# A change to a kernel

A Trainium2 kernel in raw Bass. Each change is traced through the code before it is run; then its result is given, and at the end why.

## The inputs

From the reference program:

~~~python
D_MODEL = 1024
BATCH = 1
SEQ = 256
DEPTH = 2
CHUNK = 64
EPS = 1e-6
CONV_CH = D_MODEL // 2
CONV_WIDTH = 31
GLA_HEADS = 4
GLA_DK = D_MODEL // 16
GLA_DV = D_MODEL // 8
GLA_GATE_RANK = 16
GLA_GATE_TAU = 16.0
FOX_HEADS = 16
FOX_HD = D_MODEL // FOX_HEADS
Q_BLOCK = 128
PEER_HEADS = 8
PEER_NKEYS = 128
PEER_N = PEER_NKEYS * PEER_NKEYS
PEER_QDIM = 256
PEER_TOPK = 16
PEER_TOKEN_BLOCK = 128
EVEN_IN = 2 * CONV_CH + 2 * GLA_HEADS * GLA_DK + 2 * GLA_HEADS * GLA_DV + GLA_GATE_RANK
ODD_IN = 3 * FOX_HEADS * FOX_HD + FOX_HEADS
DEPTH_2 = 1
N_Q_HEADS = 8
N_KV_HEADS = 2
HEAD_DIM = 64
Q_GROUP = N_Q_HEADS // N_KV_HEADS
ATT_WIDTH = N_Q_HEADS * HEAD_DIM
KV_WIDTH = N_KV_HEADS * HEAD_DIM
WINDOW = 128
ATT_BLOCK = 128
SGU_WIDTH = D_MODEL // 2
SGU_GROUPS = 8
SGU_GROUP_DIM = SGU_WIDTH // SGU_GROUPS
SGU_CHUNK = 128
N_BRANCHES = 2
IN_WIDTH = ATT_WIDTH + 2 * KV_WIDTH + 2 * SGU_WIDTH + N_BRANCHES * D_MODEL
D_FF = 256 * ((8 * D_MODEL // 3 + 255) // 256)
def setup_inputs(seed=0):
    out = dict(first_inputs(seed))
    for name, value in second_inputs(seed + 1).items():
        if name != "x":
            out[name + "_2"] = value
    return out
def setup_inputs(seed=0):
    import zlib
    import numpy as np
    out = dict(_drawn_inputs(seed))
    spreads = {}
    factors = {'ev_conv_ln_b': 4.533,
     'ev_gate_b': 2.918,
     'od_q_norm_g': 4.445,
     'od_k_norm_g': 4.658,
     'ffn_norm': 3.79,
     'q_norm_2': 8.0,
     'k_norm_2': 8.0,
     'sinks_2': 115.264,
     'sgu_norm_2': 5.371,
     'conv_b_2': 4.786,
     'b_s_2': 3.157,
     'ffn_norm_2': 2.836}
    for name, (base, spread) in spreads.items():
        noise = np.random.default_rng([zlib.crc32(name.encode()), seed]).standard_normal(out[name].shape)
        drawn = base * np.exp(spread * noise) if base else spread * noise
        out[name] = jnp.asarray(drawn.astype(out[name].dtype))
    for name, factor in factors.items():
        out[name] = (out[name] * factor).astype(out[name].dtype)
    return out
~~~

## The kernel

This version passes the check below. Parts that the changes do not touch are left out, as marked.

~~~python
from contextlib import ExitStack
import numpy as np
import concourse.bass as bass
from concourse import mybir
F32 = mybir.dt.float32
F32R = mybir.dt.float32r
BF16 = mybir.dt.bfloat16
F16 = mybir.dt.float16
I32 = mybir.dt.int32
U16 = mybir.dt.uint16
U32 = mybir.dt.uint32
ALU = mybir.AluOpType
ACT = mybir.ActivationFunctionType
AX = mybir.AxisListType
P = 128
T = 256
TB = T // P
D = 1024
KC = D // P
# ... lines 20 to 22 left out
RING = 3
BODY = 6
# ... lines 25 to 35 left out
FH, HD = 16, 64
PH, NK, TOPK = 8, 128, 16
NEG_BIG = -3.0e38
QH, KVH, GROUP = 8, 2, 4
SG, SGD = 8, 64
# ... lines 41 to 47 stand in the diff
    ctx = ExitStack()
    with ctx:
        def sb(name, shape, dt=F32):
# ... lines 51 to 53 left out
        bank = [ctx.enter_context(nc.psum_tensor(f"bank{i}", [P, 512], F32)) for i in range(8)]
# ... lines 55 to 61 left out
        one = sb("one", [P, 1])
# ... lines 63 to 67 left out
        qk_gain = sb("qk_gain", [P, 4])
# ... lines 69 to 102 left out
        def b3(ap, n):
            return ap.rearrange("p (a b) -> p a b", a=n)
        xv, sqv = b3(xT[:, :], KC), b3(sq, KC)
        x_both = b3(x_parts[:, :], KC)
        xh, xl = x_both[:, :, 0:T], x_both[:, :, T:2 * T]
# ... lines 108 to 138 left out
        o_qk, o_sq = carve(16 * T), carve(16 * T)
        o_n = o_sq
        o_v = carve(TB * D)
        o_z = [carve(T) for _ in range(6)]
        fx_tab = carve(FH * 3 * P)
# ... lines 144 to 146 left out
        fx_y = carve(TB * D)
# ... lines 148 to 153 left out
        s_qk, s_sq, s_n = carve(6 * T), carve(6 * T), carve(6 * T)
# ... lines 155 to 184 left out
        rows_dram = nc.dram_tensor("rows_dram", (FH, T), F32).ap()
        names = """gains_loaded ev_raw ev_squares ev_turned ev_tokens ev_blank ev_tables_loaded tables_loaded keys_loaded od_tables_loaded sb_tables_loaded stored
# ... lines 187 to 198 left out
            sb_sq sb_sum sb_log sb_root sb_qk_ready sgu_mean sgu_log gate_open sgu_root sgu_v_ready sgu_w_ready
# ... lines 200 to 202 left out
        x_quarter = [sem(f"x_quarter{i}") for i in range(4)]
        POOL, DVE, WHOLE = range(3)
        HALF = NK // 2
# ... lines 206 to 213 stand in the diff
                ("sb_in_c", "sb_in", 24, POOL), ("sb_ab", "sb_ab", 8, POOL), ("sb_out", "sb_out", 8, POOL),
                ("up", "up", 4, (POOL, DVE)), ("up_b", "up", 2 * FC - 4, DVE), ("down", "down", FC, DVE)]
        starts, maker = {}, []
        for name, _, count, who in RUNS:
            starts[name] = len(maker)
            maker += [who[j % 2] if isinstance(who, tuple) else who for j in range(count)]
# ... lines 220 to 228 left out
        def unit_bank(u):
            return bank[u % UNITS]
# ... lines 231 to 245 left out
        def _(sp):
            def load(src, k):
                dst = ring[:, k % RING, :]
                sp.dma_start(b3(dst, 2) if len(src.shape) == 3 else dst, src).then_inc(slot_loaded[k % RING], 16)
            def stream(name, array, count):
                k0, at = starts[name], 0
# ... lines 252 to 257 stand in the diff
                    return a[array][j]
                while (array, at) in loaded:
                    at += 1
                loaded.update((array, at + j) for j in range(count))
                done = 0
                while done < min(RING, count):
                    if k0 + done >= RING:
                        sp.wait_ge(*low_bits(k0 + done - RING))
                    load(piece(at + done), k0 + done)
                    if k0 + done == 0:
# ... lines 268 to 274 stand in the diff
                            sp.wait_ge(*low_bits(k0 + j, i))
                            load(a[array][bass.ds(i * BODY + (at + done + j), 1)].rearrange("o p n -> (o p) n"), k0 + done + j)
                    done += BODY * loops
                for j in range(done, count):
# ... lines 279 to 301 left out
        def _(pool):
# ... lines 303 to 324 left out
            def low(k, i=0, w=0):
                pool.wait_ge(g["w_hi_done"], i * BODY + highs_up_to(k))
                pool.tensor_tensor(w_lo[:, k % RING, :], ring[:, k % RING, :], w_hi[:, k % RING, :].bitcast(F32),
                                   ALU.subtract).then_inc(g["lo_pool"], 1)
# ... lines 329 to 338 left out
            def lows(name, first, end):
                k0 = starts[name] + first
                loops = (end - first) // BODY
                if loops > 1:
                    with pool.Fori(0, loops) as i:
                        for j in range(BODY):
                            if maker[k0 + j] == POOL:
                                low(k0 + j, i)
                else:
                    loops = 0
                for j in range(BODY * loops, end - first):
                    if maker[k0 + j] == POOL:
                        low(k0 + j)
            pool.memset(e_at, 0.0).then_inc(g["ev_blank"], 1)
            for layer in range(2):
                lows(f"wq{layer}", 0, 16)
                pool.wait_ge(g["x_lo_done"], (4, 16)[layer])
# ... lines 356 to 364 left out
                            quadruple(layer, groups * half + 3 + q, i)
                    for m in range(3 + 3 * loops, groups):
                        quadruple(layer, groups * half + m)
# ... lines 368 to 374 stand in the diff
                        step(pool.affine_select(out=tab[:, :, dst], in_=tab[:, :, src], compare_op=ALU.is_ge, fill=-1e30,
# ... lines 376 to 381 stand in the diff
                    lows("sb_in", 0, RING)
                    pool.wait_ge(g["x_ready"], 4 * 4)
# ... lines 384 to 406 left out
        def _(act):
# ... lines 408 to 410 left out
            def high(k, i=0):
# ... lines 412 to 415 left out
                if last >= 0:
                    act.wait_ge(g["pieces_used"], i * BODY + (last + 1))
                A(w_hi[:, k % RING, :], ring[:, k % RING, :], ACT.Copy).then_inc(g["w_hi_done"], 1)
            def highs(to):
                while nh[0] < min(to, total_pieces):
                    if maker[nh[0]] != WHOLE:
                        high(nh[0])
                    nh[0] += 1
            def split(src, ready):
                if n[0]:
                    act.wait_ge(g["pieces_used"], n[0])
                for j in range(4):
                    ready(j)
                    A(xh[:, 2 * j:2 * j + 2, :], b3(src[:, j * 512:(j + 1) * 512], 2), ACT.Copy).then_inc(g["x_hi_done"], 1)
            def raw_norm(k, each, units):
                def square(j):
                    act.wait_ge(g["x_ready"], 4 * (k - 1) + j + 1)
                    A(sq[:, j * 512:(j + 1) * 512], xT[:, j * 512:(j + 1) * 512], ACT.Square).then_inc(g["norm_squared"], 1)
                def raw(j):
# ... lines 435 to 441 left out
                act.wait_ge(g["pieces_used"], n[0])
# ... lines 443 to 454 left out
                A(bank[4][:, T:2 * T], rr, ACT.Copy).then_inc(g["root_spread"], 1)
# ... lines 456 to 458 left out
                for j in range(4):
# ... lines 460 to 462 left out
                    else:
                        act.wait_ge(g["pieces_used"], n[0])
                    A(xh[:, 2 * j:2 * j + 2, :], b3(h32[:, j * 512:(j + 1) * 512], 2), ACT.Copy).then_inc(g["x_hi_done"], 1)
                highs(n[0] + 2)
                if k != G_FFN2:
                    act.wait_ge(g["units_out"], u[0])
            def roots(pairs, count, log, done, value, sums_ready=None):
                for k, (dst, sums) in enumerate(pairs):
                    if sums_ready:
                        act.wait_ge(g[sums_ready], value + k + 1)
                    A(dst, sums, ACT.Ln, bias=eps[:, 0:1], scale=1.0 / count).then_inc(g[log], 1)
                if sums_ready:
                    highs(n[0] + 3)
                for k, (dst, _) in enumerate(pairs):
                    act.wait_ge(g[log], value + k + 1)
                    A(dst, dst, ACT.Exp, scale=-0.5).then_inc(g[done], 1)
            def unit(outs, func=ACT.Copy, pieces=2, scale=1.0, view=None):
                n[0] += pieces
                highs(n[0] + 2)
                act.wait_ge(g["pieces_used"], n[0])
                src = unit_bank(u[0])[:, 0:pieces * T]
                if view:
                    src = view(src)
                A(outs, src, func, scale=scale).then_inc(g["units_out"], 1)
                u[0] += 1
            def token_major(dst, width, j):
                return dst.rearrange("p (b n) -> p b n", b=TB)[:, :, j * T:(j + 1) * T]
            def unit_loop(units, dst_of, func=ACT.Copy):
                loops = units // UNITS
                highs(n[0] + 2)
                if func != ACT.Copy:
                    nc.scalar.preload_act_table(func)
                if loops:
                    with act.Fori(0, loops) as i:
                        for q in range(UNITS):
                            for j in range(2):
                                high(n[0] + 2 * q + 2 + j, i)
                            act.wait_ge(g["pieces_used"], i * BODY + (n[0] + 2 * q + 2))
                            A(dst_of(i, q), unit_bank(u[0] + q)[:, :], func).then_inc(g["units_out"], 1)
                n[0] += BODY * loops
                nh[0] += BODY * loops
                u[0] += UNITS * loops
                for q in range(units % UNITS):
                    unit(dst_of(loops, q), func)
# ... lines 507 to 596 left out
            def experts(layer):
                raw_norm(1 + 2 * layer, layer == 1, 8)
                for s in range(8):
                    act.wait_ge(g["key_scored"], 8 * layer + s + 1)
                    A(sco[:, s * 512:(s + 1) * 512], bank[4 + s % 4][:, :], ACT.Copy).then_inc(g["scores_out"], 1)
                def gelu(s, i=0):
                    act.wait_ge(g["summed"], i * BODY + (NK * layer + 2 * s + 2))
                    v = big[:, bass.ds(i * BODY * T + s * 512, 512)]
                    A(v, v, ACT.Gelu).then_inc(g["units_out"], 1)
                def second_half(p, i=0):
                    act.wait_ge(g["pieces_used"], i * BODY + (of_u[layer] + p + 1))
                    A(half_at(p), expert_bank(p)[:, T:2 * T],
                      ACT.Copy).then_inc(g["copied"], 1)
# ... lines 610 to 645 left out
                def v_chunk(k, i=0):
                    A(xh[:, (first_v + k) % RING, :], big[:, bass.ds(i * BODY * T + k * T, T)], ACT.Copy).then_inc(g["ax_hi"], 1)
# ... lines 648 to 671 left out
            def attention(p, filler):
                def exps(h):
                    S, PR, sm = p["s"][h % 2], p["p"][h % 2], p["small"][:, (h % 2) * 8:(h % 2) * 8 + 8]
                    act.wait_ge(g["at_masked"], p["base"] + h + 1)
                    A(PR[:, 0:P], S[:, 0:P], ACT.Exp, bias=sm[:, 0:1], accum_out=sm[:, 2:3])
                    A(PR[:, P:3 * P], S[:, P:3 * P], ACT.Exp, bias=sm[:, 1:2], accum_out=sm[:, 3:4])
                    last = A(sm[:, 4:6], sm[:, 0:2], ACT.Exp, bias=sinks[:, h:h + 1])
                    last.then_inc(g["at_exped"], 1)
                exps(0)
                for h in range(p["heads"]):
# ... lines 682 to 688 left out
                    A(p["pt"][h % 2], bank[6][:, 0:3 * P], ACT.Copy).then_inc(g["at_pt"], 1)
                    if h % 2:
                        act.wait_ge(g["at_mixed"], c + 1)
                        A(p["y"][:, h // 2, :], bank[7][:, 0:T], ACT.Copy).then_inc(g["at_y"], 1)
            def fox():
                def exps(h):
                    S, PR, top = fx_s[h % 4], fx_p[h % 4], fx_max[:, (h % 4) * 2:(h % 4) * 2 + 2]
                    act.wait_ge(g["fox_masked"], h + 1)
                    A(PR[:, 0:P], S[:, 0:P], ACT.Exp, bias=top[:, 0:1], scale=-1.0, accum_out=fox_sum(fx_sum, h, 0))
                    A(PR[:, P:3 * P], S[:, P:3 * P], ACT.Exp, bias=top[:, 1:2], scale=-1.0,
                      accum_out=fox_sum(fx_sum, h, 1)).then_inc(g["fox_exped"], 1)
                def turned_out(h):
                    act.wait_ge(g["fox_turned"], h + 1)
                    A(fx_pt[h % 4], bank[h % 4][:, 0:3 * P], ACT.Copy).then_inc(g["fox_pt_act"], 1)
                def high_half(half):
                    for j in range(2):
# ... lines 705 to 744 stand in the diff
            raw_norm(G_MIX2, False, 3)
            unit(s_v, pieces=1)
            act.wait_ge(g["units_out"], u[0])
            for s in range(3):
                A(s_sq[:, s * 512:(s + 1) * 512], s_qk[:, s * 512:(s + 1) * 512], ACT.Square).then_inc(g["sb_sq"], 1)
# ... lines 750 to 768 left out
            act.wait_ge(g["units_out"], u[0])
# ... lines 770 to 779 left out
            def half_out(m, j, i=0):
                act.wait_ge(g["pieces_used"], i * BODY + (n[0] + 2 * m + j + 1))
                if m >= 5:
                    act.wait_ge(g["ff_in"], i * BODY + (2 * (m - 5) + j + 1))
                A(f_half[(2 * m + j) % BODY], bank[f_bank[m % 3][j]][:, T:2 * T], ACT.Copy).then_inc(g["ff_half"], 1)
            def last_tap(m, i=0):
                if m < 2:
                    act.wait_ge(g["units_out"], u[0] + m + 1)
# ... lines 788 to 819 left out
            def down_chunk(k, i=0):
                A(xh[:, (first_down + k) % RING, :], f_act[:, bass.ds(i * BODY * T + k * T, T)], ACT.Copy).then_inc(g["ax_hi"], 1)
# ... lines 822 to 848 left out
        def _(dve):
# ... lines 850 to 857 left out
            xs, ax = [0], [0]
            def low_pair(src, j):
                dve.wait_ge(g["x_hi_done"], 4 * xs[0] + j + 1)
                c = slice(2 * j, 2 * j + 2)
                V.tensor_tensor(xl[:, c, :], b3(src, KC)[:, c, :], xh[:, c, :].bitcast(F32), ALU.subtract).then_inc(g["x_lo_done"], 1)
# ... lines 863 to 866 left out
            def low(k, i=0):
                dve.wait_ge(g["w_hi_done"], i * BODY + highs_up_to(k))
                V.tensor_tensor(w_lo[:, k % RING, :], ring[:, k % RING, :], w_hi[:, k % RING, :].bitcast(F32),
                                ALU.subtract).then_inc(g["lo_dve"], 1)
# ... lines 871 to 980 left out
            V.tensor_tensor(e_glr, unit_bank(0)[:, 0:T], rr, ALU.mult).then_inc(g["units_out"], 1)
# ... lines 982 to 1148 left out
            def top16(vals, idx, src, groups, width, every, keep_up):
                done = [0]
# ... lines 1151 to 1170 left out
            def experts(layer):
# ... lines 1172 to 1175 left out
                def keep_up(to=None):
                    to = added[0] + 1 if to is None else to
# ... lines 1178 to 1189 left out
                for tb in range(TB):
# ... lines 1191 to 1223 left out
                    V.tensor_tensor(slot3[:, (2 * TB + tb) * P:(2 * TB + tb + 1) * P].rearrange("p (h k) -> p h k", h=PH),
                                    cvv, cvv[:, :, 0:1].to_broadcast([P, PH, 16]), ALU.subtract).then_inc(g["gate_shifted"], 1)
# ... lines 1226 to 1282 left out
                with dve.Fori(0, groups // 3) as i:
                    for q in range(3):
# ... lines 1285 to 1287 left out
                        if q == 0:
                            dve.wait_ge(g["units_out"], u[0] - 32)
# ... lines 1290 to 1302 left out
                src = lambda k, i: big[:, bass.ds(i * BODY * T + k * T, T)]
# ... lines 1304 to 1311 left out
                dve.wait_ge(g["units_out"], u[0])
# ... lines 1313 to 1321 left out
                low(k0 + HALF - 1)
                chunk(k0, HALF - 1, src)
                ax[0] += HALF
                accumulated(f"v{layer}b", HALF, lambda k, i: src(HALF + k, i))
# ... lines 1326 to 1332 stand in the diff
                step(V.tensor_scalar(o_z[3], o_z[0], 0.0, None, ALU.min))
                settle()
                dve.wait_ge(g["od_z_log"], 1)
                step(V.tensor_tensor(o_z[4], o_z[2], o_z[3], ALU.subtract))
                settle()
                step(V.memset(o_z[0], 1.0))
                settle()
                V.tensor_tensor_scan(o_z[5], o_z[0], o_z[4], 0.0, ALU.mult, ALU.add).then_inc(g["od_bias_ready"], 1)
            def fox():
                def mask(h):
                    S, top = fx_s[h % 4], fx_max[:, (h % 4) * 2:(h % 4) * 2 + 2]
                    tab = fx_tab[:, h * 3 * P:(h + 1) * 3 * P]
                    dve.wait_ge(g["fox_score"], h + 1)
                    for b, cols in enumerate((slice(0, P), slice(P, 3 * P))):
                        last = V.tensor_tensor_reduce(S[:, cols], bank[h % 4][:, cols], tab[:, cols], -1.0, -NEG_BIG,
                                                      ALU.add, ALU.min, top[:, b:b + 1])
                    last.then_inc(g["fox_masked"], 1)
                def turned_out(h):
                    dve.wait_ge(g["fox_turned"], h + 1)
                    V.tensor_copy(fx_pt[h % 4], bank[h % 4][:, 0:3 * P]).then_inc(g["fox_pt_dve"], 1)
                def scale_half(half):
                    dve.wait_ge(g["fox_mixed"], 8 * half + 8)
# ... lines 1355 to 1364 stand in the diff
                        c = slice(2 * j, 2 * j + 2)
# ... lines 1366 to 1387 stand in the diff
                    if h < p["heads"]:
                        c = p["base"] + h
                        S, sm = p["s"][h % 2], p["small"][:, (h % 2) * 8:(h % 2) * 8 + 8]
# ... lines 1391 to 1396 left out
                        first = V.tensor_reduce(sm[:, 0:1], S[:, 0:P], AX.X, ALU.max, negate=True)
# ... lines 1398 to 1412 left out
            o_out = lambda s: b3(o_qk[:, s * 512:(s + 1) * 512], 2)
            raw_norm(G_OD, False, [("low", 2), ("low", 3), ("root", 0), ("h", 0), (o_out, 0), ("low", 4), ("low", 5), (o_out, 1), ("low", 6),
                                   ("split", 0), ("split", 1), ("split", 2), ("split", 3), (o_out, 2)])
# ... lines 1416 to 1426 stand in the diff
            n[0] += 25
            residual(8, True)
            experts(1)
            s_out = lambda s: b3(s_qk[:, s * 512:(s + 1) * 512], 2)
            raw_norm(G_MIX2, False, [("low", 3), ("root", 0), ("h", 0), (s_out, 0), ("low", 4), ("low", 5), (s_out, 1),
# ... lines 1432 to 1434 left out
            dve.wait_ge(g["units_out"], u[0] + 6)
            for tb in range(TB):
                v = s_gv[:, tb * 512:(tb + 1) * 512]
# ... lines 1438 to 1444 stand in the diff
                V.scalar_tensor_tensor(s_vn[:, tb * 512:(tb + 1) * 512], s_gv[:, tb * 512:(tb + 1) * 512],
                                       s_small[:, 6 + tb:7 + tb], s_norm, ALU.mult, ALU.mult).then_inc(g["sgu_v_ready"], 1)
# ... lines 1447 to 1453 left out
            dve.wait_ge(g["units_out"], u[0] + 8)
# ... lines 1455 to 1458 left out
            dve.wait_ge(g["units_out"], u[0])
            n[0] += 31
            gates = s_gate.rearrange("p (b c t) -> p b c t", b=2, c=KC)
            for c in range(KC):
                dve.wait_ge(g["pieces_used"], n[0] + c + 1)
# ... lines 1464 to 1545 left out
        def _(pe):
# ... lines 1547 to 1551 left out
            def raw_units(k, each, units):
# ... lines 1553 to 1559 left out
                def released(dst, w, ready):
                    hi, lo, low_ready = w
                    low_ready()
                    for c in range(KC):
                        rows = slice(c * P, (c + 1) * P)
# ... lines 1565 to 1572 left out
                for s in range(units):
# ... lines 1574 to 1577 left out
                    if u[0] >= UNITS:
                        pe.wait_ge(g["units_out"], u[0] - UNITS + 1)
                    for j in range(2):
# ... lines 1581 to 1583 left out
                        else:
                            last = features(dst, w, (wait("raw_hi"), wait("raw_lo")) if s == j == 0 else None)
                        last.then_inc(g["pieces_used"], 1)
# ... lines 1587 to 1590 left out
            xs, ax, sums = [0], [0], [0]
# ... lines 1592 to 1595 left out
            def weights_in_turn(at, i):
                k = n[0] + at
                pe.wait_ge(g["w_hi_done"], i * BODY + highs_up_to(k))
                return w_hi[:, k % RING, :], w_lo[:, k % RING, :], lambda: pe.wait_ge(*low_bits(k, i))
            def next_split():
                base = 4 * xs[0]
                xs[0] += 1
                def wait(half):
                    return lambda c: None if c % 2 else pe.wait_ge(g[half], base + c // 2 + 1)
                return wait("x_hi_done"), wait("x_lo_done")
            def features(dst, w, ready=None):
                hi, lo, low_ready = w
                rows = [slice(c * P, (c + 1) * P) for c in range(KC)]
                if ready:
                    low_ready()
                for c in range(KC):
                    if ready:
                        ready[0](c)
                    mm(dst, hi[:, rows[c]], xh[:, c, :], start=(c == 0), stop=False)
                    if ready:
                        mm(dst, lo[:, rows[c]], xh[:, c, :], start=False, stop=False)
                    else:
                        mm(dst, hi[:, rows[c]], xl[:, c, :], start=False, stop=False)
                if not ready:
                    low_ready()
                for c in range(KC):
                    if ready:
                        ready[1](c)
                        last = mm(dst, hi[:, rows[c]], xl[:, c, :], start=False, stop=(c == KC - 1))
                    else:
                        last = mm(dst, lo[:, rows[c]], xh[:, c, :], start=False, stop=(c == KC - 1))
                return last
            def tokens(dst, w, ready=None):
                hi, lo, low_ready = w
                low_ready()
                for b in range(TB):
                    for c in range(KC):
                        rows, t = slice(c * P, (c + 1) * P), slice(b * P, (b + 1) * P)
                        mm(dst[:, t], xh[:, c, t], hi[:, rows], start=(c == 0), stop=False)
# ... lines 1635 to 1647 stand in the diff
                            mm(dst, xh[:, 4 * j + c, t], hi[:, cols], start=first, stop=False, skip_group_check=True)
# ... lines 1649 to 1655 stand in the diff
                    last.then_inc(g["pieces_used"], 1)
                n[0] += 2
                u[0] += 1
            def unit(make, pieces=2, at=0, q=0, i=0, ready=None):
                if u[0] + q >= UNITS:
                    pe.wait_ge(g["units_out"], i * UNITS + (u[0] + q - UNITS + 1))
                for j in range(pieces):
                    w = weights_in_turn(at + j, i)
                    make(unit_bank(u[0] + q)[:, j * T:(j + 1) * T], w, ready if j == 0 else None).then_inc(g["pieces_used"], 1)
            def one_unit(make, pieces=2, ready=None):
                unit(make, pieces, ready=ready)
                n[0] += pieces
                u[0] += 1
            def unit_loop(units):
                loops = units // UNITS
                if loops:
                    with pe.Fori(0, loops) as i:
                        for q in range(UNITS):
                            unit(features, 2, 2 * q, q, i)
                n[0] += BODY * loops
                u[0] += UNITS * loops
                for q in range(units % UNITS):
                    one_unit(features)
            def wide(dst, k, i=0, ready=None, freeing=False):
                pe.wait_ge(g["w_hi_done"], i * BODY + highs_up_to(k))
                hi, lo = w_hi[:, k % RING, :], w_lo[:, k % RING, :]
                rows = [slice(c * P, (c + 1) * P) for c in range(KC)]
# ... lines 1683 to 1706 left out
                last.then_inc(g["pieces_used"], 1)
# ... lines 1708 to 1721 left out
            def add_to_stream():
                ready = next_split()
                for j in range(8):
                    w = weights_in_turn(0, 0)
                    features(bank[4 + j // 2][:, (j % 2) * T:(j % 2 + 1) * T], w, ready if j == 0 else None).then_inc(g["pieces_used"], 1)
                    n[0] += 1
            def clear_banks():
                any_finite = ident[:, :].bitcast(BF16)
                for j in range(4):
                    for half in range(2):
                        mm(bank[4 + j][:, half * T:(half + 1) * T], zeros[:, :], any_finite, start=(half == 0), stop=False,
                           skip_group_check=True)
            def accumulate(count, spread=None, final=True, peeled=0):
                def piece(at, i=0, final=False):
                    hi, lo = weights(at, i)
# ... lines 1737 to 1745 left out
                    last.then_inc(g["pieces_used"], 1)
# ... lines 1747 to 1813 left out
            def level(at, lv):
# ... lines 1815 to 1822 left out
                for f in range(2):
                    for b in range(TB):
                        for r in range(2):
                            rows = slice(64 * r, 64 * r + 64)
# ... lines 1827 to 1861 left out
            for c, dst in ((0, bank[7][:, 0:256]), (2, bank[7][:, 256:512]), (1, bank[6][:, 0:256])):
                for h in range(GH):
                    rows = slice(64 * (c % 2), 64 * (c % 2) + 64)
# ... lines 1865 to 1873 left out
            def outputs(r):
                rows = slice(64 * r, 64 * r + 64)
# ... lines 1876 to 1894 left out
            for j in range(8):
# ... lines 1896 to 1908 left out
                last.then_inc(g["pieces_used"], 1)
# ... lines 1910 to 1921 left out
            def experts(layer):
                raw_units(1 + 2 * layer, layer == 1, 8)
                pe.wait_ge(g["units_out"], u[0])
# ... lines 1925 to 1933 left out
                ready = next_split()
# ... lines 1935 to 1980 left out
            def attention(p, filler):
                def score(h):
                    c = p["base"] + h
                    rows = slice(64 * (h % 2), 64 * (h % 2) + 64)
# ... lines 1985 to 2011 left out
                    mm(dst, p["v"](0, h), PT[:, 0:T], start=True, stop=False)
                    mm(dst[:, P:T], p["v"](1, h), PT[:, T:3 * P], start=False, stop=True).then_inc(g["at_mixed"], 1)
# ... lines 2014 to 2020 stand in the diff
                    for lo, b, keys in ((0, 0, P), (P, 1, 2 * P)):
                        for h in (2 * j, 2 * j + 1):
                            at = 64 * (h % 2)
                            last = mm(bank[h % 4][:, lo:lo + keys], qk[at:at + 64, j, b * P:(b + 1) * P],
                                      qk[at:at + 64, 8 + j, 0:keys], start=True, stop=True)
                            if b:
                                last.then_inc(g["fox_score"], 1)
# ... lines 2028 to 2032 left out
                def mix(h):
                    pe.wait_ge(g["fox_pt_dve" if h % 2 else "fox_pt_act"], h // 2 + 1)
                    PT, cols = fx_pt[h % 4], slice((h % 8) * HD, (h % 8 + 1) * HD)
                    y = [bank[4 + 2 * (h // 8) + b][:, cols] for b in range(TB)]
                    v = [o_v[:, b * D + h * HD:b * D + h * HD + HD] for b in range(TB)]
                    mm(y[0], PT[:, 0:P], v[0], start=True, stop=True)
# ... lines 2039 to 2086 stand in the diff
            pe.wait_ge(g["units_out"], u[0] - UNITS + 1)
            pe.wait_ge(g["h_ready"], KC * G_MIX2)
            for b in range(TB):
                for c in range(KC):
                    last = mm(unit_bank(u[0])[:, b * P:(b + 1) * P], b3(h32, KC)[:, c, b * P:(b + 1) * P],
                              ring[:, n[0] % RING, c * P:(c + 1) * P], start=(c == 0), stop=(c == KC - 1))
            last.then_inc(g["pieces_used"], 1)
            n[0] += 1
            u[0] += 1
            ready = next_split()
            for c in range(KC):
                ready[0](c)
                ready[1](c)
            for s in range(2):
                token_unit()
            for s in range(2):
# ... lines 2103 to 2109 stand in the diff
            pe.wait_ge(g["sb_qk_ready"], 3)
            for gr in range(SG):
                for b in range(TB):
# ... lines 2113 to 2118 left out
            pe.wait_ge(g["units_out"], u[0])
            ready = next_split()
            for c in range(KC):
                if c >= 4:
                    pe.wait_ge(g["merged_out"], c - 3)
                hi, lo = weights(0, 0)
                for half in range(2):
                    for k in range(4 * half, 4 * half + 4):
# ... lines 2127 to 2129 left out
                        dst, rows = bank[c % 4][:, half * T:(half + 1) * T], slice(k * P, (k + 1) * P)
# ... lines 2131 to 2133 left out
                last.then_inc(g["pieces_used"], 1)
# ... lines 2135 to 2138 left out
            def up_unit(m, at, i=0, ready=None):
                for j in range(2):
                    if m >= 5:
                        pe.wait_ge(g["ff_in"], i * BODY + (2 * (m - 5) + j + 1))
                    elif m >= 3:
                        pe.wait_ge(g["units_out"], u[0])
                    wide(bank[f_bank[m % 3][j]], n[0] + at + j, i, None if j else ready, (m, j) == (FC - 1, 1))
            ready = next_split()
# ... lines 2147 to 2161 left out
def columns(w, order=None):
# ... lines 2163 to 2172 left out
def layout(i):
# ... lines 2174 to 2203 left out
    o["qk_gain"] = np.stack([np.tile(np.asarray(v)[0], 2) for v in
# ... lines 2205 to 2216 left out
    both = np.arange(2 * FC).reshape(2, FC).T.reshape(-1)
# ... lines 2218 to 2234 left out
~~~

## The check

Each version is built for the chip and then run in the instruction-level simulator with its race detector on. The run must end, and the outputs must be finite and agree with the reference within bounds. A version can fail by a data race, a semaphore race, a deadlock, NaN or inf, wrong values, a read of memory that it has not written, or a refusal by the build. The simulator fills memory that was never written with NaN and refuses most reads of bytes that still belong to an earlier tile.

## Change 1, to the kernel above

~~~diff
--- before.py
+++ after.py
@@ -41,7 +41,9 @@
 D_FF = 2816
 FC = D_FF // P
 FAR = 1e33
-SUM_GROUPS = [(0, 1, 2), (3, 4, 5), (6, 7), ()]
+SUM_ORDER = (0, 4, 1, 5, 2, 6, 3, 7)
+SUM_GROUPS = [(0, 1, 2), (3, 4, 5), (6, 7)]
+OD_ORDER = tuple(range(6)) + (16,) + tuple(range(6, 16)) + tuple(range(17, 25))
 G_EV, G_PEER0, G_OD, G_PEER1, G_MIX2, G_FFN2 = range(6)
 NORMS = 6
 def build(nc, a, out):
@@ -206,8 +208,8 @@
         RUNS = [("ev_in", "ev_in", 21, WHOLE), ("ev_out", "ev_out", 8, WHOLE),
                 ("wq0", "wq0", 16, POOL), ("u0", "u0", HALF, POOL), ("u0b", "u0", HALF, DVE),
                 ("v0", "v0", HALF, DVE), ("v0b", "v0", HALF, DVE),
-                ("od_in", "od_in", 2, POOL), ("od_in_b", "od_in", 12, DVE),
-                ("od_in_c", "od_in", 11, POOL), ("od_out", "od_out", 8, POOL),
+                ("od_in", "od_in", 2, POOL), ("od_in_b", "od_in", 15, DVE),
+                ("od_in_c", "od_in", 8, POOL), ("od_out", "od_out", 8, POOL),
                 ("wq1", "wq1", 16, POOL), ("u1", "u1", HALF, POOL), ("u1b", "u1", HALF, DVE),
                 ("v1", "v1", HALF, DVE), ("v1b", "v1", HALF, DVE),
                 ("sb_in", "sb_in", 3, POOL), ("sb_in_b", "sb_in", 3, DVE), ("sb_in_v", "sb_in", 1, WHOLE),
@@ -252,6 +254,8 @@
                 def piece(j):
                     if array == "ev_in":
                         return a[array][EV_ORDER[j]]
+                    if array == "od_in":
+                        return a[array][OD_ORDER[j]]
                     if array == "ev_out":
                         half, pair = 1 - j // 4, 2 * (j % 4)
                         return a[array][pair:pair + 2, :, half * 512:(half + 1) * 512].rearrange("o p n -> p o n")
@@ -268,7 +272,7 @@
                         for j in range(4):
                             sp.dma_start(xT[:, j * 512:(j + 1) * 512], a["x"][:, j * 512:(j + 1) * 512]).then_inc(x_quarter[j], 16)
                     done += 1
-                loops = (count - done) // BODY if not array.startswith("ev_") else 0
+                loops = (count - done) // BODY if not array.startswith("ev_") and array != "od_in" else 0
                 if loops:
                     with sp.Fori(0, loops) as i:
                         for j in range(BODY):
@@ -368,7 +372,6 @@
                 if layer == 0:
                     lows("od_in", 0, 2)
                     pool.wait_ge(g["x_ready"], 4 * 2)
-                    lows("od_in_c", 0, 11)
                     pool.wait_ge(g["fox_rows_spread"], 16)
                     tab = fx_tab.rearrange("p (h c t) -> p h c t", h=FH, c=3)
                     for dst, src in ((0, 1), (2, 2)):
@@ -376,6 +379,7 @@
                                                 base=0, pattern=[[0, FH], [-1, P]], channel_multiplier=1))
                     settle()
                     pool.memset(neg_row[:, 0:1], 0.0).then_inc(g["fox_table_ready"], 1)
+                    lows("od_in_c", 0, 8)
                     pool.wait_ge(g["od_qk_ready"], 8)
                     lows("od_out", 0, 8)
                 else:
@@ -705,40 +709,54 @@
                         act.wait_ge(g["fox_back"], 2 * half + j + 1)
                         c = slice(4 * half + 2 * j, 4 * half + 2 * j + 2)
                         A(xh[:, c, :], b3(bank[(4, 0)[half] + j][:, :], 2), ACT.Copy).then_inc(g["x_hi_done"], 1)
+                roots([(o_n[:, s * 512:(s + 1) * 512], bank[6 + k][:, :]) for k, s in enumerate(SUM_ORDER[6:])], HD,
+                      "od_log", "od_root", 6, "od_sum")
+                for h in range(4):
+                    exps(h)
+                n[0] += 2
                 act.wait_ge(g["pieces_used"], n[0])
+                A(token_major(o_v, D, 3), b3(bank[4][:, :], TB), ACT.Copy).then_inc(g["units_out"], 1)
+                u[0] += 1
                 for j in range(FH // 2):
-                    exps(2 * j)
-                    if j:
-                        turned_out(2 * j - 2)
-                    exps(2 * j + 1)
-                turned_out(FH - 2)
-                high_half(0)
+                    turned_out(2 * j)
+                    if j + 2 < FH // 2:
+                        exps(2 * j + 4)
+                        exps(2 * j + 5)
+                    if 1 <= j <= RING:
+                        highs(n[0] + j)
+                    if j == 6:
+                        high_half(0)
                 high_half(1)
             experts(0)
             raw_norm(G_OD, False, 3)
-            unit_loop(5, lambda i, q: o_qk[:, bass.ds(i * 1536 + (3 * 512 + q * 512), 512)])
             unit(o_z[0], pieces=1)
+            def o_unit(s):
+                unit(o_qk[:, s * 512:(s + 1) * 512])
+            o_unit(3)
             act.wait_ge(g["od_z_in"], 1)
             A(o_z[1], o_z[0], ACT.Abs).then_inc(g["act_step"], 1)
             act.wait_ge(g["act_step"], 3)
             A(o_z[1], o_z[1], ACT.Exp, scale=-1.0).then_inc(g["act_step"], 1)
             act.wait_ge(g["act_step"], 4)
             A(o_z[2], o_z[1], ACT.Ln, bias=1.0).then_inc(g["od_z_log"], 1)
+            o_unit(4)
+            act.wait_ge(g["od_bias_ready"], 1)
+            act.dma_start(rows_dram, o_z[5][0:FH, :]).then_inc(g["fox_rows_out"], 16)
+            o_unit(5)
+            act.wait_ge(g["fox_rows_out"], 16)
+            act.dma_start(fx_tab.rearrange("p (h t) -> p h t", h=FH)[:, :, P:3 * P],
+                          rows_dram.partition_broadcast(P)).then_inc(g["fox_rows_spread"], 16)
+            o_unit(6)
+            o_unit(7)
             act.wait_ge(g["units_out"], u[0])
-            for j in range(4):
-                for s in SUM_GROUPS[j]:
-                    A(o_sq[:, s * 512:(s + 1) * 512], o_qk[:, s * 512:(s + 1) * 512], ACT.Square).then_inc(g["od_sq"], 1)
+            for j in range(3):
+                for k in SUM_GROUPS[j]:
+                    v = slice(SUM_ORDER[k] * 512, (SUM_ORDER[k] + 1) * 512)
+                    A(o_sq[:, v], o_qk[:, v], ACT.Square).then_inc(g["od_sq"], 1)
                 unit(token_major(o_v, D, j), view=lambda s: b3(s, TB))
-                if j == 0:
-                    act.wait_ge(g["od_bias_ready"], 1)
-                    act.dma_start(rows_dram, o_z[5][0:FH, :]).then_inc(g["fox_rows_out"], 16)
-                if j == 1:
-                    act.wait_ge(g["fox_rows_out"], 16)
-                    act.dma_start(fx_tab.rearrange("p (h t) -> p h t", h=FH)[:, :, P:3 * P],
-                                  rows_dram.partition_broadcast(P)).then_inc(g["fox_rows_spread"], 16)
-                roots([(o_n[:, s * 512:(s + 1) * 512], bank[4 + s % 4][:, :]) for s in SUM_GROUPS[j]], HD,
-                      "od_log", "od_root", 3 * j, "od_sum")
-            highs(n[0] + 3)
+                if j < 2:
+                    roots([(o_n[:, SUM_ORDER[k] * 512:(SUM_ORDER[k] + 1) * 512], bank[4 + k % 4][:, :]) for k in SUM_GROUPS[j]], HD,
+                          "od_log", "od_root", 3 * j, "od_sum")
             fox()
             others(8)
             experts(1)
@@ -1326,7 +1344,7 @@
                 residual(NK, False)
             experts(0)
             def log_sigmoid_rows():
-                dve.wait_ge(g["units_out"], u[0] + 9)
+                dve.wait_ge(g["units_out"], u[0] + 4)
                 dve.wait_ge(g["od_tables_loaded"], 16)
                 V.tensor_scalar(o_z[0], o_z[0], o_fb[:, 0:1], None, ALU.add).then_inc(g["od_z_in"], 1)
                 dve.wait_ge(g["od_z_in"], 1)
@@ -1355,10 +1373,11 @@
                     inv = fx_inv[:, 16 * half:16 * half + 16]
                     step(V.reciprocal(inv, fx_sum[:, 16 * half:16 * half + 16]))
                     settle()
-                    for b in range(TB):
-                        of_head = inv[:, 8 * b:8 * b + 8].rearrange("p (h o) -> p h o", o=1).to_broadcast([P, 8, HD])
-                        V.tensor_tensor(b3(fx_y[:, b * D + half * 512:b * D + half * 512 + 512], 8),
-                                        b3(bank[4 + 2 * half + b][:, :], 8), of_head, ALU.mult).then_inc(g["fox_scaled"], 1)
+                    for q in range(2):
+                        for b in range(TB):
+                            of_head = inv[:, 8 * b + 4 * q:8 * b + 4 * q + 4].rearrange("p (h o) -> p h o", o=1).to_broadcast([P, 4, HD])
+                            V.tensor_tensor(b3(fx_y[:, b * D + half * 512 + q * T:b * D + half * 512 + (q + 1) * T], 4),
+                                            b3(bank[4 + 2 * half + b][:, q * T:(q + 1) * T], 4), of_head, ALU.mult).then_inc(g["fox_scaled"], 1)
                 def low_half(half):
                     for j in (2 * half, 2 * half + 1):
                         dve.wait_ge(g["x_hi_done"], 4 * xs[0] + j + 1)
@@ -1366,22 +1385,24 @@
                         V.tensor_tensor(xl[:, c, :], b3(bank[(4, 0)[half] + j % 2][:, :], 2), xh[:, c, :].bitcast(F32),
                                         ALU.subtract).then_inc(g["x_lo_done"], 1)
                 settle()
+                for h in range(4):
+                    mask(h)
                 for j in range(FH // 2):
-                    mask(2 * j)
-                    if j:
-                        turned_out(2 * j - 1)
-                    mask(2 * j + 1)
+                    turned_out(2 * j + 1)
+                    if j + 2 < FH // 2:
+                        mask(2 * j + 4)
+                        mask(2 * j + 5)
                     if j == 5:
                         scale_half(0)
-                turned_out(FH - 1)
+                    if j == 6:
+                        low_half(0)
                 scale_half(1)
-                low_half(0)
                 low_half(1)
                 xs[0] += 1
-            def head_norm(first, count, raw, dst, gain, root, ready):
-                for s in range(first, count):
+            def head_norm(order, raw, dst, gain, root, ready):
+                for k, s in enumerate(order):
                     v = dst[:, s * 512:(s + 1) * 512]
-                    dve.wait_ge(g[root], s + 1)
+                    dve.wait_ge(g[root], k + 1)
                     V.scalar_tensor_tensor(v, raw[:, s * 512:(s + 1) * 512], gain(s), v, ALU.mult, ALU.mult).then_inc(g[ready], 1)
             def attention(p):
                 for h in range(p["heads"] + 1):
@@ -1416,11 +1437,13 @@
             dve.wait_ge(g["tables_loaded"], 32)
             step(V.tensor_scalar(qk_gain[:, 0:1], qk_gain[:, 0:1], HD ** -0.5, None, ALU.mult))
             step(V.tensor_scalar(qk_gain[:, 2:3], qk_gain[:, 2:3], HD ** -0.5, None, ALU.mult))
-            for k in range(5, 12):
+            for k in range(5, 8):
                 low(starts["od_in_b"] + k)
             log_sigmoid_rows()
+            for k in range(8, 15):
+                low(starts["od_in_b"] + k)
             of_qk = lambda s: qk_gain[:, 0:1] if s < 4 else qk_gain[:, 1:2]
-            head_norm(0, 8, o_qk, o_n, of_qk, "od_root", "od_qk_ready")
+            head_norm(SUM_ORDER, o_qk, o_n, of_qk, "od_root", "od_qk_ready")
             dve.wait_ge(g["fox_table_ready"], 1)
             fox()
             u[0] += 13
@@ -1438,7 +1461,7 @@
                 step(V.tensor_tensor(s_gv2[:, tb * 512:(tb + 1) * 512], v, v, ALU.mult))
             settle()
             V.tensor_reduce(s_small[:, 0:2], b3(s_gv2, TB), AX.X, ALU.add).then_inc(g["sgu_mean"], 1)
-            head_norm(0, 3, s_qk, s_n, lambda s: qk_gain[:, 2:3] if s < 2 else qk_gain[:, 3:4],
+            head_norm(range(3), s_qk, s_n, lambda s: qk_gain[:, 2:3] if s < 2 else qk_gain[:, 3:4],
                       "sb_root", "sb_qk_ready")
             dve.wait_ge(g["sgu_root"], 1)
             for tb in range(TB):
@@ -1635,13 +1658,15 @@
                         mm(dst[:, t], xl[:, c, t], hi[:, rows], start=False, stop=False)
                         last = mm(dst[:, t], xh[:, c, t], lo[:, rows], start=False, stop=(c == KC - 1))
                 return last
-            def token_unit():
+            def token_unit(to=None):
                 if u[0] >= UNITS:
                     pe.wait_ge(g["units_out"], u[0] - UNITS + 1)
+                if to is None:
+                    to = unit_bank(u[0])
                 for j in range(2):
                     hi, lo, low_ready = weights_in_turn(j, 0)
                     for b in range(TB):
-                        dst, t = unit_bank(u[0])[:, b * T:(b + 1) * T], slice(b * P, (b + 1) * P)
+                        dst, t = to[:, b * T:(b + 1) * T], slice(b * P, (b + 1) * P)
                         for c in range(4):
                             cols = slice(c * T, (c + 1) * T)
                             first = j == 0 and b == 0 and c == 0
@@ -1649,7 +1674,7 @@
                             mm(dst, xl[:, 4 * j + c, t], hi[:, cols], start=False, stop=False, skip_group_check=True)
                     low_ready()
                     for b in range(TB):
-                        dst, t = unit_bank(u[0])[:, b * T:(b + 1) * T], slice(b * P, (b + 1) * P)
+                        dst, t = to[:, b * T:(b + 1) * T], slice(b * P, (b + 1) * P)
                         for c in range(4):
                             cols = slice(c * T, (c + 1) * T)
                             last = mm(dst, xh[:, 4 * j + c, t], lo[:, cols], start=False, stop=False, skip_group_check=True)
@@ -2014,7 +2039,7 @@
             def fox():
                 qk = b3(o_n, 16)
                 def scores(j):
-                    pe.wait_ge(g["od_qk_ready"], 4 + j // 2 + 1)
+                    pe.wait_ge(g["od_qk_ready"], 2 * (j // 2) + 2)
                     if j >= 2:
                         pe.wait_ge(g["fox_pt_act"], j - 1)
                         pe.wait_ge(g["fox_pt_dve"], j - 1)
@@ -2039,48 +2064,79 @@
                     mm(y[1], PT[:, P:2 * P], v[0], start=True, stop=False)
                     mm(y[1], PT[:, 2 * P:3 * P], v[1], start=False, stop=True).then_inc(g["fox_mixed"], 1)
                 def back(half):
-                    pe.wait_ge(g["fox_scaled"], 2 * half + 2)
                     for j in range(2):
+                        pe.wait_ge(g["fox_scaled"], 4 + 2 * (j + 1) if half else 4)
                         for c in (4 * half + 2 * j, 4 * half + 2 * j + 1):
                             for b in range(TB):
                                 at = (c % 2) * T + b * P
                                 last = nc.tensor.transpose(bank[(4, 0)[half] + j][:, at:at + P],
                                                            fx_y[:, b * D + c * P:b * D + (c + 1) * P], ident[:, :])
                         last.then_inc(g["fox_back"], 1)
+                both_low = 4 * xs[0] + 2
+                ready = next_split()
+                def projected(j, half, w, ready=None):
+                    hi, lo, low_ready = w
+                    low_ready()
+                    dst = bank[4 + j // 2][:, (j % 2) * T:(j % 2 + 1) * T]
+                    for c in range(4 * half, 4 * half + 4):
+                        if ready:
+                            ready[0](c)
+                        rows = slice(c * P, (c + 1) * P)
+                        mm(dst, hi[:, rows], xh[:, c, :], start=(c == 0 and j % 2 == 0), stop=False, skip_group_check=True)
+                        mm(dst, lo[:, rows], xh[:, c, :], start=False, stop=False, skip_group_check=True)
+                    for c in range(4 * half, 4 * half + 4):
+                        if ready:
+                            ready[1](c)
+                        last = mm(dst, hi[:, c * P:(c + 1) * P], xl[:, c, :], start=False, stop=False, skip_group_check=True)
+                    return last
+                pe.wait_ge(g["units_out"], u[0])
                 scores(0)
+                scores(1)
+                pe.wait_ge(g["od_log"], 5)
+                token_unit(bank[4])
                 for j in range(FH // 2):
-                    if j + 1 < FH // 2:
-                        scores(j + 1)
                     turn(2 * j)
                     turn(2 * j + 1)
+                    if j == 1:
+                        pe.wait_ge(g["units_out"], u[0])
                     if j:
                         mix(2 * j - 2)
                         mix(2 * j - 1)
-                back(0)
+                    if j + 2 < FH // 2:
+                        scores(j + 2)
+                    if j == 6:
+                        back(0)
+                w = [weights_in_turn(j, 0) for j in range(RING)]
+                pe.wait_ge(g["x_lo_done"], both_low)
+                projected(0, 0, w[0])
                 mix(FH - 2)
                 mix(FH - 1)
+                projected(1, 0, w[1])
+                projected(2, 0, w[2])
                 back(1)
-                pe.wait_ge(g["x_lo_done"], 4 * xs[0] + 2)
-            def head_sums(s, src, done, mean):
-                if s >= 4:
-                    pe.wait_ge(g[mean], s - 3)
+                for j in range(RING):
+                    projected(j, 1, w[j], None if j else ready).then_inc(g["pieces_used"], 1)
+                n[0] += RING
+                for j in range(RING, 8):
+                    features(bank[4 + j // 2][:, (j % 2) * T:(j % 2 + 1) * T], weights_in_turn(0, 0)).then_inc(g["pieces_used"], 1)
+                    n[0] += 1
+            def head_sums(k, s, src, done, mean):
+                if k >= 4:
+                    pe.wait_ge(g[mean], k - 3)
                 for rows in (slice(0, 64), slice(64, 128)):
-                    last = mm(bank[4 + s % 4][rows, :], one[rows, :].to_broadcast([64, 64]), src[rows, s * 512:(s + 1) * 512],
+                    last = mm(bank[4 + k % 4][rows, :], one[rows, :].to_broadcast([64, 64]), src[rows, s * 512:(s + 1) * 512],
                               start=True, stop=True)
                 last.then_inc(g[done], 1)
             experts(0)
             raw_units(G_OD, False, 3)
-            one_unit(features, ready=next_split())
-            unit_loop(4)
-            one_unit(features, 1)
-            for j in range(4):
+            one_unit(features, 1, ready=next_split())
+            unit_loop(5)
+            for j in range(3):
                 token_unit()
-                for s in SUM_GROUPS[j]:
-                    pe.wait_ge(g["od_sq"], s + 1)
-                    head_sums(s, o_sq, "od_sum", "od_log")
-            pe.wait_ge(g["units_out"], u[0])
+                for k in SUM_GROUPS[j]:
+                    pe.wait_ge(g["od_sq"], k + 1)
+                    head_sums(k, SUM_ORDER[k], o_sq, "od_sum", "od_log")
             fox()
-            add_to_stream()
             experts(1)
             raw_units(G_MIX2, False, 3)
             pe.wait_ge(slot_loaded[n[0] % RING], 16 * (n[0] // RING + 1))
@@ -2103,7 +2159,7 @@
                 one_unit(features)
             for s in range(3):
                 pe.wait_ge(g["sb_sq"], s + 1)
-                head_sums(s, s_sq, "sb_sum", "sb_log")
+                head_sums(s, s, s_sq, "sb_sum", "sb_log")
             one_unit(features)
             pe.wait_ge(g["sgu_v_ready"], 2)
             pe.wait_ge(g["sgu_w_ready"], 1)
~~~

### Trace

1. Hunks in order.
- Constants: SUM_ORDER, three SUM_GROUPS, OD_ORDER.
- RUNS: od_in split 2 POOL, 15 DVE, 8 POOL.
- SP: `piece` maps od_in; no Fori for od_in.
- Pool: od_in_c lows move behind `fox_table_ready`.
- ACT: gate unit first, row DMAs earlier, roots 6 and 7 and the fourth token unit inside fox, exps four heads ahead.
- DVE: gate wait +9 becomes +4; `fox_scaled` is 8 steps; masks four ahead; `low_half(0)` earlier; head_norm takes an order; lows reordered.
- PE: `token_unit(to)`, scores thresholds, back waits, `projected` in banks 4 and 5, fox consumes od_out, head_sums(k, s).

2. Piece count. OD_ORDER has 6+1+10+8 = 25 entries, each of 0..24 once. RUNS give 2+15+8 = 25. Position 6 is piece 16 (gates), 7..16 are pieces 6..15, and 17..24 are the value pieces. PE uses 3 raw units (0..5), `one_unit(features, 1, ...)` (6), `unit_loop(5)` (7..16), three token units (17..22) and one in fox (23, 24). ACT counts 6, 7, 9..17, 19, 21, 23, 25, so both agree. UNITS is not printed; `n[0] += BODY * loops` beside `u[0] += UNITS * loops` at two pieces a unit makes it 3. PE's Fori runs once, so i is 0.

3. Lows. DVE makes 2..6 in raw_norm, 7..9 before `log_sigmoid_rows`, 10..16 after; Pool makes 0, 1 and 17..24. Every position has one maker.

4. Does the gate chain deadlock? `unit(o_z[0], pieces=1)` runs `highs` to index 8. `o_unit(3)` runs it to 10; high(9) needs `pieces_used` 7 and high(10) needs 8. Piece 7 has high(7) and low(7) already, so it proceeds, and low(9) finds its high. DVE then waits `units_out` +4: three raw outputs plus the gate unit, correct. DVE increments `od_z_in`, on which ACT waits after `o_unit(3)`. `o_unit(4)` needs pieces_used 11, hence low(10), which follows the scan. The scan needs only `od_z_log`, which ACT issued before `o_unit(4)`. high(12) needs pieces_used 10, and low(9) exists. It closes.

5. Row DMAs. The first follows `od_bias_ready`; the second follows `fox_rows_out` 16, a full count, which the Trainium skill's page on DMA requires before a dependent DMA. Pool waits `fox_rows_spread` 16, then lows 17..24. `o_unit(5)` to `o_unit(7)` need only DVE lows up to 16, so Pool's later start blocks nothing. fx_tab is written earlier than before, yet after a DVE result issued behind `experts(0)`, so old reads there by DVE are past.

6. Sums. For k = 0,1,2 the slices are 0,4,1 in banks 4,5,6; k = 3,4,5 are 5,2,6 in banks 7,4,5; k = 6,7 are 3,7 in banks 6,7. The late roots read `bank[6 + k]` for k 0 and 1: banks 6, 7. Bank reuse waits `od_log` k-3: k=4 waits 1, k=7 waits 4. `od_sq` counts by k, matching PE's k+1. `head_norm(SUM_ORDER...)` waits `od_root` k+1 for the same slice. ACT squares group j before waiting for token unit j; PE issues that token unit before the sums; no cycle.

7. Scores thresholds: `2 * (j // 2) + 2`. j = 0, 1 needs slices 0 and 4, the first two ready. j = 2, 3 needs 1 and 5, the first four. j = 6, 7 needs 3 and 7: count 8. Correct.

8. The fourth token unit goes to bank 4, last used by sum k=4, whose Ln is the fifth `od_log`; PE waits 5. Highs 23, 24, 25 come from `highs(n[0] + 3)` in the late roots with n = 23; high(25) needs pieces_used 23, already met. ACT copies bank 4 after pieces_used 25. PE's mix(0) first writes bank 4 at j = 1, behind `units_out` u[0]. That wait also covers bank 5's Ln (k=5), earlier in ACT's FIFO, and all of o_v.

9. Before scores(0) PE waits `units_out` through the third token unit, so banks 0..2 are read out. scores(1) takes banks 2, 3.

10. Four-ahead buffers: can mask(4) overwrite fx_s[0] while exps(0) reads it? mask(4) waits fox_score 5, from scores(2), which waits `fox_pt_act` 1 and `fox_pt_dve` 1. turned_out(0) follows turn(0), whose own wait is among lines left out; but ACT issued exps(0) before turned_out(0), and ACT is a strict FIFO. For the odd head, exps(1) likewise precedes turned_out(0) on ACT. Closed for fx_max too. fx_p[0], rewritten by exps(4), was read by turn(0), finished by then. fx_pt[0], rewritten by turned_out(4) behind turn(4), was read by mix(0) at j = 1, ahead of turn(4) in PE order; matmuls complete in program order per the Trainium skill's TensorE page. Middle trip j = 3: turn(6), turn(7), mix(4), mix(5), scores(5) waiting pt counts 4; turned_out(6), (7) come next on ACT and DVE. No cycle.

11. Late trips. scale_half(0) at DVE j = 5 needs fox_mixed 8, from PE j = 4. PE j = 6 does turn(12), turn(13), mix(10), mix(11), back(0), which needs fox_scaled 4. ACT j = 6 does turned_out(12), then high_half(0) on fox_back 1, 2; DVE j = 6 does turned_out(13), then low_half(0). PE j = 7 needs exps(14), (15), from ACT j = 5. All are issued in time.

12. Scaling. q covers heads 4q..4q+3, 256 columns = T. back(1) j = 0 waits 6 and j = 1 waits 8; its c pairs read exactly q = j. back(1) writes banks 0, 1 after turned_out(12), (13), which mix(12), (13) awaited.

13. `projected`. PE holds pieces 25..27. `highs(n[0] + j)` for j = 1..3 reaches index 27, needing pieces_used 25; Pool lows them after `od_qk_ready` 8. Is bank 4 free? `both_low` means low_half(0) is done with banks 4 and 5, itself behind ACT's copies. Order: 0 half 0, mix(14), mix(15), 1 and 2 half 0, back(1), then all half 1. scale_half(1) needs fox_mixed 16 only, ahead of back(1): no cycle.

14. Accumulation bits. projected(0,0) starts bank 4; projected(1,0) has start False and finds cleared bits, so it overwrites. projected(2,0) starts bank 5. Half 1 adds with no start in those banks between, since mix writes 6, 7 and back(1) 0, 1. Piece 3 by `features` starts bank 5 again and clears bits only, after piece 2 is complete; per the skill's PSUM page the data stays. Could a group check object to the unstopped group? Token units in banks 0..2 are likewise unstopped before scores open them with `start=True`; that makes refusal unlikely.

15. Banks 6, 7 for pieces 4..7 follow fox_scaled 8. pieces_used rises once per od_out piece, eight in all. The bodies of `others(8)` and `residual(8, True)` are left out; n enters as 25 and the bank layout matches the former `add_to_stream`. next_split is called once, as before.

16. Weighing. No fault found. The riskiest new access is projected(0,0) in bank 4 before the second half is attended; `pe.wait_ge(g["x_lo_done"], both_low)` closes it. Residual risk sits in the omitted helpers. The forecast is a pass.

Verdict before the run: it passes the check (chance of passing: 87 in 100).

### Result

The version passed the check. It also gave the right result on a Trainium2 chip.

## Why change 1 passed

A near version failed with a data race:

~~~text
PsumBankConflict: PSUM bank conflict (core 0): PE WRITE(bank4) and the earlier DVE READ(bank4) both use PSUM bank 4, partitions 0-31, and nothing orders them: the earlier instruction is DVE instruction #1412 and engine PE is only synchronized with DVE instructions through #1411.
Prior Instruction I-5966 : DVE TensorTensor wait:S[x_hi_done]>=9 out=[dt.float32r@x_parts_set+256:[[4096, 128], [512, 2], [1, 256]]] in=[dt.float32@bank4_set:[[512, 128], [1, 512]], dt.float32@x_parts_set:[[4096, 128], [512, 2], [1, 256]]] op=AluOpType.subtract  update:S[x_lo_done]++1
[cut]
~~~

From that version to this one:

~~~diff
--- before.py
+++ after.py
@@ -2073,4 +2073,5 @@
                                                            fx_y[:, b * D + c * P:b * D + (c + 1) * P], ident[:, :])
                         last.then_inc(g["fox_back"], 1)
+                both_low = 4 * xs[0] + 2
                 ready = next_split()
                 def projected(j, half, w, ready=None):
@@ -2107,5 +2108,6 @@
                         back(0)
                 w = [weights_in_turn(j, 0) for j in range(RING)]
-                projected(0, 0, w[0], ready)
+                pe.wait_ge(g["x_lo_done"], both_low)
+                projected(0, 0, w[0])
                 mix(FH - 2)
                 mix(FH - 1)
~~~

The tightest place is bank 4 at the end of `fox()`. `back(0)` puts chunks 0 and 1 of the first turned half there (chunks 2 and 3 go to bank 5), ACT copies them to `xh`, and `low_half(0)` subtracts from the same bank. `projected(0, 0, ...)` then opens bank 4 as an accumulator, before `mix(FH - 2)`. The line that keeps this right is `pe.wait_ge(g["x_lo_done"], both_low)`. `both_low = 4 * xs[0] + 2` is taken before `next_split()` raises `xs`. The message's `x_hi_done]>=9` is `4 * xs[0] + j + 1` with j = 0, so `xs` is 2 and `both_low` is 10: both subtractions, from banks 4 and 5, are done. Each follows its ACT copy, so ACT's reads are covered too.

The near version called `projected(0, 0, w[0], ready)`. There `ready[0](0)` waits only for `x_hi_done`, which orders ACT's copy but not DVE's read, and `ready[1]` comes after the first matmuls into the bank. The message names that pair: the DVE subtraction from bank 4 (#1412) and a PE write to bank 4, most likely the first `hi` matmul.

The kernel before the change waited `4 * xs[0] + 2` at the end of `fox()`, ahead of `add_to_stream()`. The rule, engines kept apart per bank and quadrant, comes from the message and from the Trainium skill's PSUM page. The near version on a chip: not run.

The trace in hindsight. The forecast was right. Step 13 decided it: bank 4 is free because `both_low` stands behind `low_half(0)`, and the near version's message confirms that this wait carries the order.

One step is false. Step 8 says "Highs 23, 24, 25 come from `highs(n[0] + 3)` in the late roots". The roots of group 1, with n = 21, already reach index 23; the third token unit's `highs(n[0] + 2)`, with n = 23, reaches 24; the late roots add only 25.

Step 2 inferred UNITS as 3. Steps 5 and 15 leaned on left-out carving and helpers, and step 14 guessed about the group check. The build and run settle those for this version.

To carry over. When a projection is moved up into a PSUM bank that still holds transposed data being split, check that PE waits for the last reader of that bank (here DVE's `x_lo_done`), not only for the copy that supplies the matmul's operand.
